# A change to a kernel

A Trainium2 kernel in raw Bass. Each change is traced through the code before it is run; then its result is given, and at the end why.

## The inputs

From the reference program:

~~~python
D_MODEL = 1024
BATCH = 1
SEQ = 256
DEPTH = 2
GRID_W = 64
CTX_LEN = 256
CHUNK = 128
A_GROUPS = 4
A_W = D_MODEL // 2
A_GROUP_DIM = A_W // A_GROUPS
B_HEAD_DIM = 64
B_W = D_MODEL // 2
B_HEADS = B_W // B_HEAD_DIM
WIN_H = 8
WIN_W = 16
MIX_IN = 2 * A_W + 3 * B_W
MIX_OUT = A_W + B_W
CONV_K = 31
CONV_W = D_MODEL
FFN = 4 * D_MODEL
N_EVEN = (DEPTH + 1) // 2
N_ODD = DEPTH // 2
EPS = 1e-6
NEG = -1e30
DEPTH_2 = 1
HEAD_DIM = 64
MOBA_HEADS = 8
DSA_HEADS = 8
N_HEADS = MOBA_HEADS + DSA_HEADS
MIX_WIDTH = N_HEADS * HEAD_DIM
MOBA_WIDTH = MOBA_HEADS * HEAD_DIM
DSA_WIDTH = DSA_HEADS * HEAD_DIM
MOBA_BLOCK = 256
MOBA_TOPK = 3
IDX_HEADS = 4
IDX_DIM = 64
DSA_TOPK_MAX = 256
N_BUCKETS = 32
MAX_DISTANCE = 4096
PEER_HEADS = 8
PEER_NKEYS = 128
PEER_EXPERTS = PEER_NKEYS * PEER_NKEYS
PEER_DKEY = 256
PEER_TOPK = 16
Q_CHUNK = 128
T_CHUNK = 128
PROJ_WIDTH = 3 * MOBA_WIDTH + 3 * DSA_WIDTH + IDX_HEADS * IDX_DIM + IDX_DIM + IDX_HEADS
_drawn_inputs = setup_inputs
def setup_inputs(seed=0):
    out = dict(first_inputs(seed))
    for name, value in second_inputs(seed + 1).items():
        if name != "x":
            out[name + "_2"] = value
    return out
def setup_inputs(seed=0):
    import zlib
    import numpy as np
    out = dict(_drawn_inputs(seed))
    spreads = {}
    factors = {'ln_v_g': 5.24,
     'b_sp': 2.967,
     'rpb': 8.0,
     'b_pw1': 8.0,
     'b_dw': 6.36,
     'ln_c_g': 4.646,
     'ln_c_b': 8.0,
     'b_pw2': 7.309,
     'b_ada_2': 3.113,
     'norm_attn_2': 6.692,
     'norm_ffn_2': 6.301,
     'norm_final_2': 2.798}
    for name, (base, spread) in spreads.items():
        noise = np.random.default_rng([zlib.crc32(name.encode()), seed]).standard_normal(out[name].shape)
        drawn = base * np.exp(spread * noise) if base else spread * noise
        out[name] = __import__('jax').numpy.asarray(drawn.astype(out[name].dtype))
    for name, factor in factors.items():
        out[name] = (out[name] * factor).astype(out[name].dtype)
    return out
~~~

## The kernel

This version passes the check below. Parts that the changes do not touch are left out, as marked.

~~~python
from contextlib import ExitStack
import concourse.bass as bass
from concourse import mybir
F32 = mybir.dt.float32
F32R = mybir.dt.float32r
U32 = mybir.dt.uint32
ALU = mybir.AluOpType
ACT = mybir.ActivationFunctionType
AX = mybir.AxisListType
NEG = -1e30
GONE = -3e38
EPS = 1e-6
SLOTS, MSLOTS = 4, 2
SPLITS = 3
COLS = [("c", 8), ("cc", 8), ("c2", 8), ("bm0", 48), ("bm1", 48), ("bm2", 48), ("ng", 32), ("lng", 4),
        ("bpw1", 16), ("wdw", 248), ("bdw", 8), ("lcg", 8), ("lcb", 8), ("bpw2", 8), ("na", 8), ("nf", 8), ("fg", 8)]
class Engine:
    def __init__(self, name, eng, sem):
        self.name, self.eng, self.sem, self.n, self.seen = name, eng, sem, 0, {}
    def wait(self, *marks):
        for m in marks:
            if m is None:
                continue
            if isinstance(m, list):
                self.wait(*m)
                continue
            key, sem, v = m
            if self.seen.get(key, 0) < v:
                self.eng.wait_ge(sem, v)
                self.seen[key] = v
    def did(self, ins):
        self.n += 1
        ins.then_inc(self.sem, 1)
        return (self.name, self.sem, self.n)
class Place:
    def __init__(self, ap, name=None, sem=None):
        self.ap, self.name, self.sem, self.n, self.free, self.here, self.read = ap, name, sem, 0, [], None, []
class Rota:
    def __init__(self, places):
        self.places, self.at = places, -1
    def next(self):
        self.at = (self.at + 1) % len(self.places)
        return self.places[self.at]
def program(nc, A, out):
    ctx = ExitStack()
    with ctx:
        def sb(name, shape, dt=F32):
            return ctx.enter_context(nc.sbuf_tensor(name, shape, dt))
        def sem(name):
            return ctx.enter_context(nc.semaphore(name))
        PE = Engine("pe", nc.tensor, sem("s_pe"))
        V = Engine("v", nc.vector, sem("s_v"))
        S = Engine("s", nc.scalar, sem("s_s"))
        G = Engine("g", nc.gpsimd, sem("s_g"))
        SP = Engine("sp", nc.sync, None)
        te, ve, se, ge = nc.tensor, nc.vector, nc.scalar, nc.gpsimd
# ... lines 57 to 59 left out
        HID = sb("HID", [128, 7168])
# ... lines 61 to 64 left out
        On = sb("On", [128, 512])
# ... lines 66 to 69 left out
        ident = sb("ident", [128, 128])
# ... lines 71 to 73 left out
        M = sb("M", [128, 4, 48])
        ab = sb("ab", [128, 6, 8])
        rr = sb("rr", [128, 2, 256])
        sums = sb("sums", [128, 64])
        g2row = sb("g2row", [128, 1024])
        identr = sb("identr", [128, 128], F32R)
        early = ctx.enter_context(ExitStack())
        def esb(name, shape, dt=F32):
            return early.enter_context(nc.sbuf_tensor(name, shape, dt))
        ring = sb("ring", [128, SLOTS + MSLOTS, 2048])
        hH, hL = esb("hH", [128, 8, 256], F32R), esb("hL", [128, 8, 256], F32R)
        XB = esb("XB", [128, 4096], F32R)
        XH = XB[:, 0:2048].rearrange("p (k t) -> p k t", k=8)
        XL = XB[:, 2048:4096].rearrange("p (k t) -> p k t", k=8)
        WB = esb("WB", [128, SPLITS, 2, 1024], F32R)
        def f(ap):
            return ap.bitcast(F32)
        col, at = {}, 0
# ... lines 92 to 94 left out
        banks = [ctx.enter_context(nc.psum_tensor(f"ps{i}", [128, 512], F32)) for i in range(8)]
        B8 = [Place(b) for b in banks]
        psum6, psum4 = Rota(B8[:6]), Rota(B8[:4])
        use4 = [False]
        def bank():
            return (psum4 if use4[0] else psum6).next()
        OB = B8[6:]
        slots = [Place(ring[:, i, :], f"slot{i}", sem(f"s_slot{i}")) for i in range(SLOTS + MSLOTS)]
        slots, mslots = Rota(slots[:SLOTS]), Rota(slots[SLOTS:])
        n_once = [0]
        def once(dst, src, eng=SP, *marks):
            n_once[0] += 1
            s = sem(f"s_once{n_once[0]}")
            eng.wait(*marks)
            eng.eng.dma_start(dst, src).then_inc(s, 16)
            return (f"once{n_once[0]}", s, 16)
        def load(src, ring=slots):
            p = ring.next()
            SP.wait(*p.free)
            assert p.n == 0 or p.free
            p.n += 16
            nc.sync.dma_start(p.ap, src).then_inc(p.sem, 16)
            p.here = (p.name, p.sem, p.n)
            p.free = []
            return p
# ... lines 120 to 125 left out
        m_id = G.did(ge.affine_select(out=ident[:], in_=ident[:], compare_op=ALU.not_equal, fill=1.0, base=0,
                                      pattern=[[-1, 128]], channel_multiplier=1))
# ... lines 128 to 146 left out
        def split_next():
# ... lines 148 to 164 left out
            E = G if pool_helps[0] and (u == 3 or (kind == "down" and u == 1)) else V
# ... lines 166 to 171 left out
        def take(name):
            while len(ready) < SPLITS and plan:
                split_next()
            got = ready.pop(0)
            assert got[0] == name
            rate[1] += rate[0]
            while rate[1] >= 1:
                rate[1] -= 1
                mods()
            PE.wait(got[4])
            return got[2], got[3], got[5]
        m_M = {}
# ... lines 184 to 235 left out
        units = mod_units()
        def mods(n=1):
            for _ in range(n):
                next(units, None)
        nb = [0]
        def rstd(p, scale=1.0):
            i = nb[0] % 2
            nb[0] += 1
            r = rr[:, i, :]
            t = V.did(ve.tensor_scalar(r, p.ap[:, 0:256], scale, EPS, ALU.mult, ALU.add))
            p.free = [t]
            S.wait(t)
            t = S.did(se.activation(r, r, ACT.Sqrt))
            V.wait(t)
            t = V.did(ve.reciprocal(r, r))
            return r, t
        sq_free = []
        def moments(src, marks):
            p = bank()
            S.wait(sq_free)
            for kt in range(8):
                S.wait(marks[kt])
                t = S.did(se.activation(sq[:, kt, :], src[:, kt, :], ACT.Square))
                PE.wait(t, m_onesn, *(p.free if kt == 0 else []))
                mm = te.matmul(p.ap[:, 0:256], onesn[:], sq[:, kt, :], start=(kt == 0), stop=(kt == 7))
            V.wait(PE.did(mm))
            return p
# ... lines 263 to 279 left out
        def norm_plain(src, marks, a, dst):
            r, t = rstd(moments(src, marks))
            V.wait(t)
            return [V.did(ve.scalar_tensor_tensor(out=dst[:, kt, :], in0=src[:, kt, :], scalar=a[:, kt:kt + 1],
                                                  in1=r, op0=ALU.mult, op1=ALU.mult)) for kt in range(8)]
        na = [0]
        def affine(layer, half, g, mark):
            i = na[0] % 6
            na[0] += 1
            V.wait(mark)
            t = V.did(ve.scalar_tensor_tensor(out=ab[:, i, :], in0=M[:, layer, 24 * half + 8:24 * half + 16], scalar=1.0,
                                              in1=g, op0=ALU.add, op1=ALU.mult))
            return ab[:, i, :], t, M[:, layer, 24 * half:24 * half + 8]
        def rows_of(name, outs, tiles=4):
            for m in range(tiles):
                wh, wl, place = take(name)
                for hi, lo, marks, use in outs:
                    p = bank()
                    PE.wait(*p.free)
                    for kt in range(8):
                        PE.wait(marks[kt])
                        c = slice(kt * 128, kt * 128 + 128)
                        te.matmul(p.ap[:, 0:256], wh[:, c], hi[:, kt, :], start=(kt == 0), stop=False)
                        te.matmul(p.ap[:, 0:256], wh[:, c], lo[:, kt, :], start=False, stop=False)
                        mm = te.matmul(p.ap[:, 0:256], wl[:, c], hi[:, kt, :], start=False, stop=(kt == 7))
                    t = PE.did(mm)
                    place.free = [t]
                    p.free = [use(m, p.ap[:, 0:256], t)]
        def toks_of(name, outs):
            bk = [(o, j, bank()) for o in outs for j in range(2)]
            for u in range(4):
                wh, wl, place = take(name)
                for (hi, lo, marks, use), j, p in bk:
                    PE.wait(*(p.free if u == 0 else []))
                    for i in range(2):
                        kt = 2 * u + i
# ... lines 316 to 324 left out
        turn = [0]
        def copy(dst, src, t, scale=None):
            turn[0] += 1
            if turn[0] % 2:
                S.wait(t)
                return S.did(se.activation(dst, src, ACT.Copy))
            V.wait(t)
            return V.did(ve.tensor_copy(dst, src))
# ... lines 333 to 336 left out
        t_p = [None, None]
        for kt in range(8):
            w = load(A["wm0"][kt], mslots if kt in (4, 5) else slots)
            V.wait(w.here, m_sc[0], t_c)
            S.wait(w.here, m_sc[1], t_p[kt % 2])
            if kt == 0:
                t_c = V.did(ve.tensor_scalar(sums_c, w.ap, sc3[:, 0, 0:1], None, ALU.mult))
                t = t_x = S.did(se.activation(sums_x, w.ap, ACT.Copy, scale=sc3[:, 1, 0:1]))
            else:
# ... lines 346 to 348 left out
                G.wait(t, t_x)
                t_x = t_p[kt % 2] = G.did(ge.tensor_tensor(sums_x, sums_x, prod[kt % 2], ALU.add))
            w.free = [t_c, t]
        def mod0(sums, t, row):
            p = bank()
            PE.wait(t, m_ones, *p.free)
            for j in range(16):
                mm = te.matmul(p.ap[:, j:j + 1], sums[:, j * 128:j * 128 + 128], ones[:, 0:1], start=True, stop=True)
            V.wait(PE.did(mm), m_cols)
            t = V.did(ve.tensor_tensor(M[:, row, 0:16], p.ap[:, 0:16], col["bm0"][:, 0:16], ALU.add))
            p.free = [t]
            return t
        m_M0 = mod0(sums_c, t_c, 0)
        a, t_a, b = affine(0, 0, col["ng"][:, 0:8], [m_M0, m_cols])
        h_m = norm(xT, [m_x] * 8, a, t_a, b, m_M0, hH, hL, x_stats)
        while len(ready) < SPLITS:
            split_next()
        m_c = once(cT[:], A["cxT"])
# ... lines 367 to 378 left out
        def use(j, ps, t):
            S.wait(t)
            t_gel[j] = S.did(se.activation(gel[:, j, :], ps, ACT.Gelu_apprx_tanh))
            return t_gel[j]
        toks_of("w_in", [(hH, hL, h_m, use)])
        t_u = []
        def use(m, ps, t):
            S.wait(t)
            t_u.append(S.did(se.activation(uT[:, m, :], ps, ACT.Gelu_apprx_tanh)))
            return t_u[-1]
        rows_of("w_in", [(hH, hL, h_m, use)])
        t_gn = []
        for j in range(2):
            gv = gel[:, j, :].rearrange("p (g c) -> p g c", g=4)
            sv = gsq.rearrange("p (g c) -> p g c", g=4)
            mu, var = sums[:, 48:52], sums[:, 52:56]
            V.wait(t_gel[j])
            V.wait(V.did(ve.tensor_reduce(mu, gv, AX.X, ALU.add)))
            V.wait(V.did(ve.tensor_scalar(mu, mu, 1.0 / 128, None, ALU.mult)))
            V.wait(V.did(ve.tensor_tensor(gv, gv, mu.unsqueeze(2).broadcast_to([128, 4, 128]), ALU.subtract)))
            V.wait(V.did(ve.tensor_tensor(sv, gv, gv, ALU.mult)))
            V.wait(V.did(ve.tensor_reduce(var, sv, AX.X, ALU.add)))
# ... lines 401 to 403 left out
            V.wait(t)
            V.wait(V.did(ve.reciprocal(var, var)))
            t_gn.append(V.did(ve.tensor_tensor(gv, gv, var.unsqueeze(2).broadcast_to([128, 4, 128]), ALU.mult)))
            V.wait(t_gn[-1])
        t_q = []
        def use(m, ps, t):
            t_q.append(copy(qT[:, m, :], ps, t))
            return t_q[-1]
        rows_of("w_in", [(hH, hL, h_m, use)])
        m_Mc = mod0(sums_x, t_x, 3)
        V.wait(m_Mc)
# ... lines 415 to 418 left out
        def keep(dst, marks, c=slice(0, 256)):
            def use(m, ps, t):
                marks.append(copy(dst[:, m, c], ps, t))
                return marks[-1]
            return use
        rows_of("w_in", [(hH, hL, h_m, keep(kT, t_k)), (XH, XL, hc_m, keep(kT, t_k, slice(256, 512)))])
        t_v = []
        toks_of("w_in", [(hH, hL, h_m, keep(vN[:, 0:2, :], t_v, slice(0, 512))),
                         (XH, XL, hc_m, keep(vN[:, 2:4, :], t_v, slice(0, 512)))])
        def to_cat(base, n, src, t):
            c = slice(n * 128, n * 128 + 128)
            s3 = src.rearrange("p (g c) -> p g c", g=4)
            S.wait(t)
            t = S.did(se.activation(XH[:, base:base + 4, c], s3, ACT.Copy))
            V.wait(t)
            t = V.did(ve.tensor_tensor(XL[:, base:base + 4, c], s3, f(XH[:, base:base + 4, c]), ALU.subtract))
            V.wait(t)
            return t
        t_cat = []
        for n in range(2):
            p = bank()
            PE.wait(t_gn[n], m_wsp, *p.free)
            for g in range(4):
                mm = te.matmul(p.ap[:, g * 128:g * 128 + 128], gel[:, n, g * 128:g * 128 + 128],
                               wsp[:, g * 128:g * 128 + 128], start=True, stop=True)
            t = PE.did(mm)
            V.wait(t, m_bsp, t_u)
            for g in range(4):
                t1 = V.did(ve.scalar_tensor_tensor(out=gsq[:, g * 128:g * 128 + 128], in0=p.ap[:, g * 128:g * 128 + 128],
                                                   scalar=col["lng"][:, g:g + 1], in1=bsp[:, g * 128:g * 128 + 128],
                                                   op0=ALU.mult, op1=ALU.add))
            p.free = [t1]
            V.wait(t1)
            t = V.did(ve.tensor_tensor(gm.rearrange("p (g c) -> p g c", g=4), gsq.rearrange("p (g c) -> p g c", g=4),
                                       uT[:, :, n * 128:n * 128 + 128], ALU.mult))
            t = to_cat(0, n, gm, t)
        t_cat.append(t)
        def attend(units, keys, q_of, k_of, v_of, score, base, marks, step=lambda: None):
            st, done = {}, []
            use4[0] = True
            PE.wait(m_id, marks)
            def head(i):
                n, h = units[i]
                nk = keys(n)
                p = bank()
                PE.wait(*p.free)
                t = PE.did(te.matmul(p.ap[:, 0:nk], q_of(n, h), k_of(h, nk), start=True, stop=True))
                Pb = P2[:, i % 2, 0:nk]
                prev = st.get(i - 2)
                V.wait(t, prev and prev["t_tr"])
                S.wait(t, prev and prev["t_tr"])
                ts = score(n, h, p.ap, Pb)
                p.free = list(ts)
                V.wait(ts)
                ng = sums[:, 16 + i % 16:17 + i % 16]
                t = V.did(ve.tensor_reduce(ng, Pb, AX.X, ALU.max, negate=True))
                S.wait(t)
                t = S.did(se.activation(Pb, Pb, ACT.Exp, bias=ng, accum_out=sums[:, 8 * n + h:8 * n + h + 1]))
                st[i] = {"t_p": t}
            def turned(i):
                n, h = units[i]
                nk = keys(n)
                p = bank()
                PE.wait(st[i]["t_p"], *p.free)
                for j in range(nk // 128):
                    mm = te.transpose(p.ap[:, j * 128:j * 128 + 128], P2[:, i % 2, j * 128:j * 128 + 128], ident[:])
                t = PE.did(mm)
                st[i]["t_tr"] = t
                eng = V if i % 2 else S
                eng.wait(t, st[i - 2]["t_o"] if i >= 2 else None)
                if i % 2:
                    t = V.did(ve.tensor_copy(PT2[:, i % 2, 0:nk], p.ap[:, 0:nk]))
                else:
                    t = S.did(se.activation(PT2[:, i % 2, 0:nk], p.ap[:, 0:nk], ACT.Copy))
                p.free = [t]
                st[i]["t_pt"] = t
            def summed(i):
                n, h = units[i]
                nj = keys(n) // 128
                o = B8[4 + 2 * n + h // 4]
                PE.wait(st[i]["t_pt"], *(o.free if h % 4 == 0 else []))
                for j in range(nj):
                    mm = te.matmul(o.ap[:, h % 4 * 128:h % 4 * 128 + 128], PT2[:, i % 2, j * 128:j * 128 + 128], v_of(h, j),
                                   start=(j == 0), stop=(j == nj - 1))
                t = PE.did(mm)
                st[i]["t_o"] = t
                if h == 7:
                    V.wait(t, st[i]["t_p"], done)
                    t1 = V.did(ve.reciprocal(sums[:, 8 * n:8 * n + 8], sums[:, 8 * n:8 * n + 8]))
                    V.wait(t1)
                    for q in range(2):
                        ov = B8[4 + 2 * n + q].ap.rearrange("p (a z) -> p a z", a=2)
                        o4 = On[:, q * 256:q * 256 + 256].rearrange("p (a z) -> p a z", a=2)
                        r4 = sums[:, 8 * n + 4 * q:8 * n + 4 * q + 4].rearrange("p (a b) -> p a b", a=2)
                        for b in range(2):
                            t1 = V.did(ve.tensor_tensor(o4[:, :, 64 * b:64 * b + 64], ov[:, :, 192 * b:192 * b + 64],
                                                        r4[:, :, b:b + 1].broadcast_to([128, 2, 64]), ALU.mult))
                        B8[4 + 2 * n + q].free = [t1]
                    p = bank()
                    PE.wait(t1, *p.free)
                    for j in range(4):
                        mm = te.transpose(p.ap[:, j * 128:j * 128 + 128], On[:, j * 128:j * 128 + 128], ident[:])
                    t = to_cat(base, n, p.ap, PE.did(mm))
                    p.free = [t]
                    done.append(t)
            for i in range(len(units) + 2):
                if i < len(units):
                    head(i)
                if 1 <= i <= len(units):
                    turned(i - 1)
                if i >= 2:
                    summed(i - 2)
                step()
            use4[0] = False
            return done
        V.wait(m_bias)
        bv = bias.rearrange("p (h n k) -> p h n k", h=8, n=2)
        def score(n, h, ps, Pb):
            t2 = S.did(se.activation(Pb[:, 256:512], ps[:, 256:512], ACT.Copy, scale=0.125))
            V.wait(t2)
            t1 = V.did(ve.scalar_tensor_tensor(out=Pb[:, 0:256], in0=ps[:, 0:256], scalar=0.125, in1=bv[:, h, n, :],
                                               op0=ALU.mult, op1=ALU.add))
            return [t1, t2]
        r0 = lambda h: 64 * (h % 2)
        t_cat += attend([(n, h) for n in range(2) for h in range(8)], lambda n: 512,
                        lambda n, h: qT[r0(h):r0(h) + 64, h // 2, n * 128:n * 128 + 128],
                        lambda h, nk: kT[r0(h):r0(h) + 64, h // 2, :],
                        lambda h, j: vN[:, j, h // 2 * 128:h // 2 * 128 + 128], score, 4, t_q + t_k + t_v,
                        mods)
        t_attn1 = V.n
        x_m = [m_x] * 8
        def residual(kt0, gate, m_g):
            def use(m, ps, t):
                kt = kt0 + m
                V.wait(t, m_g, x_m[kt])
                x_m[kt] = V.did(ve.scalar_tensor_tensor(out=xT[:, kt, :], in0=ps, scalar=gate[:, kt:kt + 1],
                                                        in1=xT[:, kt, :], op0=ALU.mult, op1=ALU.add))
                return x_m[kt]
            return use
        while (0, 2) not in m_M:
            mods()
        for b in range(2):
            rows_of("w_out", [(XH, XL, [t_cat] * 8, residual(4 * b, M[:, 0, 16:24], m_M[(0, 2)]))])
        relu = HID[:, 0:2048].rearrange("p (b m t) -> p b m t", b=2, m=4)
        def mlp(layer, g, w1, w2, mod_rate):
            a, t_a, b = affine(layer, 1, g, [m_M[(layer, 3)], m_M[(layer, 4)]])
            h_m = norm(xT, x_m, a, t_a, b, m_M[(layer, 3)], hH, hL)
            use4[0] = True
            rate[0] = mod_rate
            t_h = {}
# ... lines 569 to 571 left out
            def tail():
                if tails:
                    s, m, hi, lo, r, t = tails.pop(0)
                    S.wait(t)
                    t = S.did(se.activation(hi[:, m, :], r, ACT.Copy))
                    V.wait(t)
                    t_h[(s, m)] = V.did(ve.tensor_tensor(lo[:, m, :], r, f(hi[:, m, :]), ALU.subtract))
            def down(s):
                hi = XB[:, 2048 * (s % 2):2048 * (s % 2) + 1024].rearrange("p (m t) -> p m t", m=4)
                lo = XB[:, 2048 * (s % 2) + 1024:2048 * (s % 2) + 2048].rearrange("p (m t) -> p m t", m=4)
                for u in range(4):
                    wh, wl, place = take(w2)
                    if u == 0:
                        tail()
                    o = B8[4 + u]
                    for i in range(2):
                        out_ = o.ap[:, 256 * i:256 * i + 256]
                        if s == 0 and i == 0:
                            PE.wait(*o.free)
                        for k in range(4):
                            PE.wait(t_h[(s, k)])
                            c = slice(k * 256 + i * 128, k * 256 + i * 128 + 128)
                            te.matmul(out_, wh[:, c], hi[:, k, :], start=(s == 0 and i == 0 and k == 0), stop=False,
                                      skip_group_check=True)
                            te.matmul(out_, wh[:, c], lo[:, k, :], start=False, stop=False, skip_group_check=True)
                            mm = te.matmul(out_, wl[:, c], hi[:, k, :], start=False, stop=(s == 7 and k == 3),
                                           skip_group_check=True)
                    t = PE.did(mm)
                    place.free = [t]
# ... lines 601 to 605 left out
            for s in range(8):
                hi = XB[:, 2048 * (s % 2):2048 * (s % 2) + 1024].rearrange("p (m t) -> p m t", m=4)
                lo = XB[:, 2048 * (s % 2) + 1024:2048 * (s % 2) + 2048].rearrange("p (m t) -> p m t", m=4)
                def use(m, ps, t):
                    r = relu[:, s % 2, m, :]
                    S.wait(t, down_done.get(s - 2), t_h.get((s - 2, m)))
                    t_ps = S.did(se.activation(r, ps, ACT.Relu))
                    G.wait(t_ps)
                    t = G.did(ge.tensor_tensor(r, r, r, ALU.mult))
                    tail()
                    tails.append((s, m, hi, lo, r, t))
                    return t_ps
                rows_of(w1, [(hH, hL, h_m, use)])
                if s:
                    down(s - 1)
            down(7)
            use4[0] = False
            rate[0] = 0
        while (0, 4) not in m_M:
            mods()
        mlp(0, col["ng"][:, 8:16], "ff1_0", "ff2_0", 0.6)
        m_bias2 = once(bias[:], A["bias2"], SP, ("v", V.sem, t_attn1))
        a, t_a, b = affine(1, 0, col["ng"][:, 16:24], [m_M[(1, 1)]])
        h_m = norm(xT, x_m, a, t_a, b, m_M[(1, 0)], hH, hL)
        yp = HID[:, 0:8 * 288].rearrange("p (k t) -> p k t", k=8)
        sg = HID[:, 2304:2304 + 1024].rearrange("p (m t) -> p m t", m=4)
# ... lines 632 to 639 left out
        wdw = col["wdw"].rearrange("p (k c) -> p k c", k=31)
        pool_helps[0] = False
        rate[0] = 0
        ON_V, ON_POOL, ON_PE = (1, 2, 3, 4), (0,), (5, 6, 7)
        def conv_v(kt):
            V.wait(g_m[kt])
            t = V.did(ve.tensor_scalar(yc[:, kt, :], yp[:, kt, 0:256], wdw[:, 0, kt:kt + 1], col["bdw"][:, kt:kt + 1],
                                       ALU.mult, ALU.add))
            yield True
            for k in range(1, 31):
                V.wait(t)
                t = V.did(ve.scalar_tensor_tensor(out=yc[:, kt, :], in0=yp[:, kt, k:k + 256], scalar=wdw[:, k, kt:kt + 1],
                                                  in1=yc[:, kt, :], op0=ALU.mult, op1=ALU.add))
                if k == 30:
                    y_m[kt] = t
                yield k < 30
        chains, begun = [], set()
        def pump(n):
            for _ in range(n):
                for kt in ON_V:
                    if len(chains) < 2 and kt not in begun and g_m[kt] is not None:
                        begun.add(kt)
                        chains.append(conv_v(kt))
                if not chains:
                    return
                c = chains.pop(0)
                if next(c):
                    chains.append(c)
        def conv_pool(kt):
            G.wait(g_m[kt])
            G.wait(G.did(ge.tensor_scalar(yc[:, kt, :], yp[:, kt, 0:256], wdw[:, 0, kt:kt + 1], col["bdw"][:, kt:kt + 1],
                                          ALU.mult, ALU.add)))
            for k in range(1, 31):
                G.wait(G.did(ge.tensor_scalar(ctmp, yp[:, kt, k:k + 256], wdw[:, k, kt:kt + 1], None, ALU.mult)))
                t = G.did(ge.tensor_tensor(yc[:, kt, :], yc[:, kt, :], ctmp, ALU.add))
                G.wait(t)
            y_m[kt] = t
        taken = [0]
        def use(m, ps, t):
            i = taken[0]
            taken[0] += 1
            kt = i // 2
            if i % 2 == 0:
                S.wait(t, g_m[kt - 4] if kt >= 4 else None)
                g_m[kt] = None
                sig[kt] = S.did(se.activation(sg[:, kt % 4, :], ps, ACT.Sigmoid, bias=col["bpw1"][:, 8 + kt:9 + kt]))
                pump(4)
                return sig[kt]
            V.wait(t, sig[kt], t_pad)
            t = V.did(ve.scalar_tensor_tensor(out=yp[:, kt, 15:271], in0=ps, scalar=col["bpw1"][:, kt:kt + 1],
                                              in1=sg[:, kt % 4, :], op0=ALU.add, op1=ALU.mult))
            g_m[kt] = t
            if kt in ON_POOL:
                conv_pool(kt)
            pump(4)
            return t
# ... lines 696 to 701 left out
        for kt in ON_PE:
            p = bank()
            PE.wait(g_m[kt], *p.free)
            for k in range(31):
                d, nd = nd % 8, nd + 1
                S.wait(dfree[d], m_id)
                t = S.did(se.activation(dg[:, d, :], ident[:], ACT.Copy, scale=wdw[:, k, kt:kt + 1]))
                PE.wait(t)
# ... lines 710 to 717 left out
        order = sorted(range(8), key=lambda k: (k in ON_PE, k in ON_V, k))
        for i, kt in enumerate(order):
            PE.wait(y_m[kt], *(p.free if i == 0 else []))
            mm = te.matmul(p.ap[:, 0:256], onesn[:], yc[:, kt, :], start=(i == 0), stop=(i == 7))
        V.wait(PE.did(mm), y_m)
        for kt in range(8):
            y_m[kt] = V.did(ve.tensor_tensor(yc[:, kt, :], yc[:, kt, :], p.ap[:, 0:256], ALU.subtract))
        p.free = [y_m[7]]
# ... lines 726 to 740 left out
            def use(m, ps, t):
                kt = 4 * b + m
                S.wait(t, t_gb)
                t = S.did(se.activation(tmp[:, kt, :], ps, ACT.Identity, bias=ab[:, 4, kt:kt + 1], scale=M[:, 1, 16 + kt:17 + kt]))
                V.wait(t, x_m[kt])
                x_m[kt] = V.did(ve.tensor_tensor(xT[:, kt, :], xT[:, kt, :], tmp[:, kt, :], ALU.add))
                return t
# ... lines 748 to 755 left out
        h_m = norm(xT, x_m, a, t_a, b, m_M[(2, 0)], hH, hL)
# ... lines 757 to 770 left out
        def use(m, ps, t):
            if m < 2:
                t_iq.append(copy(iq[:, m, :], ps, t))
                return t_iq[-1]
            S.wait(t)
            t1 = S.did(se.activation(sq[:, 0, :], ps, ACT.Square))
            t2 = S.did(se.activation(ik, ps, ACT.Copy))
            t_iq.append(t2)
            q = bank()
            PE.wait(t1, *q.free)
            V.wait(PE.did(te.matmul(q.ap[:, 0:256], onesn[:], sq[:, 0, :], start=True, stop=True)))
            r, t = rstd(q, 8.0)
            V.wait(t, t2)
            t_iq.append(V.did(ve.tensor_tensor(ik, ik, r, ALU.mult)))
            return t2
# ... lines 786 to 801 left out
        def pick(n):
            nk = 128 * (n + 1)
            for h in range(4):
# ... lines 805 to 814 left out
                if h:
                    V.wait(V.did(ve.tensor_tensor(sco[:, 0:nk], sco[:, 0:nk], tmp[:, 0:nk], ALU.add)))
            G.wait(("v", V.sem, V.n))
            t = G.did(ge.affine_select(out=sco[:, 0:nk], in_=sco[:, 0:nk], compare_op=ALU.is_ge, fill=NEG, base=n * 128,
                                       pattern=[[-1, nk]], channel_multiplier=1))
# ... lines 820 to 838 left out
        def score(n, h, ps, Pb):
            nk = 128 * (n + 1)
            return [V.did(ve.scalar_tensor_tensor(out=Pb, in0=ps[:, 0:nk], scalar=0.125, in1=b2[:, h, 256 - nk:256],
                                                  op0=ALU.mult, op1=ALU.add))]
        order = [(n, h) for n in range(2) for h in range(8)]
        t_pick = []
        picks = (None for n in range(2) for _ in pick(n))
        def pick_on():
            next(picks, None)
            next(picks, None)
# ... lines 849 to 852 left out
        for _ in picks:
            pass
        def score(n, h, ps, Pb):
            nk = 128 * (n + 1)
            V.wait(V.did(ve.scalar_tensor_tensor(out=Pb, in0=ps[:, 0:nk], scalar=0.125, in1=b2[:, 8 + h, 256 - nk:256],
                                                 op0=ALU.mult, op1=ALU.add)))
            return [V.did(ve.tensor_tensor(Pb, Pb, pen[:, n, 0:nk], ALU.add))]
# ... lines 860 to 869 left out
        h_m = norm(xT, x_m, a, t_a, b, m_M[(2, 3)], hH, hL)
        hN = cT.rearrange("p k t -> p (k t)").rearrange("p (j c) -> p j c", j=2)
# ... lines 872 to 877 left out
        st = af[:, 0:256].rearrange("p (j k) -> p j k", j=16)
# ... lines 879 to 899 left out
        spent = [("v", V.sem, V.n), ("s", S.sem, S.n), ("pe", PE.sem, PE.n)]
        for eng in (V, S, G):
            eng.wait(*spent)
        pool_helps[0] = False
        t_io = G.did(ge.iota(io16, pattern=[[1, 16]], base=0, channel_multiplier=0, allow_small_or_imprecise_dtypes=True))
        diag_free = [None] * 8
        dn = [0]
        t_eu, t_g, t_sc = {}, {}, {}
        def scores(n, q):
            p = bank()
            PE.wait(t_pq, m_sub, *p.free)
            for k in range(4):
                j = 4 * q + k
                mm = te.matmul(p.ap[:, k * 128:k * 128 + 128], pq[:, j, n * 128:n * 128 + 128], subk[:, j, :],
                               start=True, stop=True)
            S.wait(PE.did(mm))
            t = S.did(se.activation(sS[n][:, 4 * q:4 * q + 4, :], p.ap.rearrange("p (k n) -> p k n", k=4), ACT.Copy))
            p.free = [t]
            t_sc[(n, q)] = t
        def best16(vals, idx, src, work):
            V.wait(V.did(ve.max(vals[:, 0:8], src)))
            V.did(ve.max_index(idx[:, 0:8], vals[:, 0:8], src))
            V.wait(V.did(ve.match_replace(work, vals[:, 0:8], src, GONE)))
            V.wait(V.did(ve.max(vals[:, 8:16], work)))
            t = V.did(ve.max_index(idx[:, 8:16], vals[:, 8:16], work))
            V.wait(t)
            return t
        def route(n, h):
            V.wait(t_sc[(n, h // 2)])
            for j in (2 * h, 2 * h + 1):
                best16(st[:, j, :], ix[:, j, :], sS[n][:, j, :], wk)
                V.wait(V.did(ve.tensor_copy(ixf[:, j, :], ix[:, j, :])))
                yield
            c3 = cand.rearrange("p (a b) -> p a b", a=16)
            V.wait(V.did(ve.tensor_tensor(c3, st[:, 2 * h, :].unsqueeze(2).broadcast_to([128, 16, 16]),
                                          st[:, 2 * h + 1, :].unsqueeze(1).broadcast_to([128, 16, 16]), ALU.add)))
            V.wait(t_g.get("last"))
            yield
# ... lines 938 to 945 left out
            for s in range(2):
                yield
                V.wait(V.did(ve.tensor_tensor(eq, io16.unsqueeze(1).broadcast_to([128, 16, 16]),
                                              pf[:, s, :].unsqueeze(2).broadcast_to([128, 16, 16]), ALU.is_equal)))
                V.wait(V.did(ve.tensor_tensor(eq, eq, ixf[:, 2 * h + s, :].unsqueeze(1).broadcast_to([128, 16, 16]), ALU.mult)))
                V.wait(V.did(ve.tensor_reduce(ef[:, s, :], eq, AX.X, ALU.add)))
            V.wait(V.did(ve.scalar_tensor_tensor(out=e1, in0=ef[:, 0, :], scalar=128.0, in1=ef[:, 1, :],
                                                 op0=ALU.mult, op1=ALU.add)))
            V.wait(t_gath.get(h))
            t_eu[(n, h)] = V.did(ve.tensor_copy(eu[:, h, :], e1))
            V.wait(t_g["last"])
            V.wait(V.did(ve.reciprocal(zs[:, h:h + 1], zs[:, h:h + 1])))
            t_g[(n, h)] = V.did(ve.tensor_scalar(ge_[:, h, :], ge_[:, h, :], zs[:, h:h + 1], None, ALU.mult))
            V.wait(t_g[(n, h)])
        routes = (None for n in range(2) for h in range(8) for _ in route(n, h))
        def routed(n, h):
            while (n, h) not in t_eu:
                next(routes, None)
        t_gath = {}
        LOT = 2
        def gather(n, h, k0):
            got = []
            G.wait(t_eu[(n, h)])
            for k in range(k0, k0 + LOT):
                r = rows.next()
                G.wait(*r.free)
                r.n += 16
                nc.gpsimd.indirect_dma_start(r.ap, None, A["uv"], bass.IndirectOffsetOnAxis(ap=eu[:, h, k:k + 1], axis=0))\
                    .then_inc(r.sem, 16)
                r.here = (r.name, r.sem, r.n)
                got.append(r)
            return got
        def dot(n, h, k0, got):
            V.wait(t_nat)
            for i, r in enumerate(got):
                V.wait(r.here)
                t = V.did(ve.tensor_tensor_reduce(r.ap[:, 0:1024], r.ap[:, 0:1024], hN[:, n, :], 1.0, 0.0, ALU.mult, ALU.add,
                                                  dots[:, h, k0 + i:k0 + i + 1]))
            t_gath[h] = t
            S.wait(t)
            t = S.did(se.activation(dots[:, h, k0:k0 + LOT], dots[:, h, k0:k0 + LOT], ACT.Gelu))
            return t
        def mix(n, h, k0, got, t):
            V.wait(t, t_g[(n, h)])
            t = V.did(ve.tensor_tensor(wts[:, h, k0:k0 + LOT], dots[:, h, k0:k0 + LOT], ge_[:, h, k0:k0 + LOT], ALU.mult))
            V.wait(t)
            for i, r in enumerate(got):
                d = dn[0] % 8
                dn[0] += 1
                V.wait(diag_free[d])
                t = V.did(ve.tensor_scalar(diag[:, d, :], ident[:], wts[:, h, k0 + i:k0 + i + 1], None, ALU.mult))
                PE.wait(t, r.here)
                first, last = h == 0 and k0 + i == 0, h == 7 and k0 + i == 15
                for q in range(2):
                    o = out_ps[n][q]
                    if first:
                        PE.wait(*o.free)
                    mm = te.matmul(o.ap[:, :], diag[:, d, :], r.ap[:, 1024 + q * 512:1536 + q * 512], start=first, stop=last)
                t = PE.did(mm)
                diag_free[d] = t
                r.free = [t]
            return t
        def finish(n, t):
            V.wait(t, m_g2row, t_nat, m_nf)
            for q in range(2):
                c = slice(q * 512, q * 512 + 512)
                t = V.did(ve.tensor_tensor(hN[:, n, c], out_ps[n][q].ap[:, :], g2row[:, c], ALU.mult))
            V.wait(t)
            t = V.did(ve.tensor_tensor(xN[:, n, :], xN[:, n, :], hN[:, n, :], ALU.add))
            V.wait(t)
            ms = sums[:, 62 + n:63 + n]
            t = V.did(ve.tensor_tensor_reduce(junk, xN[:, n, :], xN[:, n, :], 1.0 / 1024, EPS, ALU.mult, ALU.add, ms))
            S.wait(t)
            t = S.did(se.activation(ms, ms, ACT.Sqrt))
            V.wait(t)
            V.wait(V.did(ve.reciprocal(ms, ms)))
            t = V.did(ve.scalar_tensor_tensor(out=xN[:, n, :], in0=xN[:, n, :], scalar=ms, in1=nfrow, op0=ALU.mult, op1=ALU.mult))
            return once(out[0, n * 128:n * 128 + 128, :], xN[:, n, :], SP, t)
        rows = Rota([])
        def add_row(ap, free):
            i = len(rows.places)
            assert free
            rows.places.append(Place(ap, f"row{i}", sem(f"s_row{i}")))
            rows.places[-1].free = free
        lots = [(n, h, k0) for n in range(2) for h in range(8) for k0 in range(0, 16, LOT)]
        queue = []
        def ask():
            n, h, k0 = lots.pop(0)
            routed(n, h)
            queue.append((n, h, k0, gather(n, h, k0)))
        t_pq, t_nat = [], []
        for s in range(4):
            def use(m, ps, t):
                t_pq.append(copy(pq[:, 4 * s + m, :], ps, t))
                return t_pq[-1]
            rows_of("wq", [(hH, hL, h_m, use)])
            scores(0, s)
            if s == 0:
                routed(0, 0)
                G.wait(m_id)
                m_idr = G.did(ge.tensor_copy(identr[:], ident[:]))
                continue
            if s == 1:
                at = slots.at - 2
            for _ in range(LOT):
                p = slots.places[at % len(slots.places)]
                at += 1
                add_row(p.ap, p.free)
            ask()
        for q in range(4):
            scores(1, q)
        for j in range(2):
            for q in range(2):
                p = bank()
                PE.wait(m_idr, *p.free)
                for k in range(4):
                    PE.wait(h_m[4 * q + k])
                    o = p.ap[:, k * 128:k * 128 + 128]
                    te.matmul(o, hH[:, 4 * q + k, j * 128:j * 128 + 128], identr[:], start=True, stop=False)
                    mm = te.matmul(o, hL[:, 4 * q + k, j * 128:j * 128 + 128], identr[:], start=False, stop=True)
                t = copy(hN[:, j, q * 512:q * 512 + 512], p.ap[:, :], PE.did(mm))
                p.free = [t]
                t_nat.append(t)
        spent = [("pe", PE.sem, PE.n), ("v", V.sem, V.n), ("s", S.sem, S.n)]
        early.close()
        xN = sb("xN", [128, 2, 1024])
        for i in range(6):
            add_row(sb(f"row{i}", [128, 2048])[:], spent)
        for eng in (V, S):
            eng.wait(*spent)
        for j in range(2):
            for q in range(2):
                p = bank()
                PE.wait(*p.free)
                for k in range(4):
                    PE.wait(x_m[4 * q + k])
                    mm = te.transpose(p.ap[:, k * 128:k * 128 + 128], xT[:, 4 * q + k, j * 128:j * 128 + 128], ident[:])
                t = copy(xN[:, j, q * 512:q * 512 + 512], p.ap[:, :], PE.did(mm))
                p.free = [t]
                t_nat.append(t)
        use4[0] = True
        out_ps = B8[4:6], B8[6:8]
        pending, fin = [], []
        def behind():
            n, h, k0, got, t = pending.pop(0)
            t = mix(n, h, k0, got, t)
            if h == 7 and k0 == 16 - LOT:
                fin.append(finish(n, t))
        while lots or queue or pending:
            if lots:
                n, h, k0 = lots[0]
                ask()
                if len(t_eu) < 8 * n + h + 3:
                    next(routes, None)
            if queue and (len(queue) > 4 or not lots):
                g = queue.pop(0)
                pending.append((*g, dot(*g)))
            if pending and (len(pending) > 1 or not queue):
                behind()
        SP.wait(*fin)
def kernel(**inputs):
    import numpy as np
    import concourse.bacc as bacc
    from concourse.bass_utils import run_bass_kernel_spmd
    x = {k: np.asarray(v) for k, v in inputs.items()}
    def column(v):
        return v.reshape(-1, 128).T
    def streamed(w):
        n = w.shape[1] // 512
        return np.ascontiguousarray(w.reshape(4, 2, 128, n, 512).transpose(3, 0, 2, 1, 4).reshape(4 * n, 128, 1024)
                                    .reshape(n, 2, 2, 128, 1024).transpose(0, 1, 3, 2, 4).reshape(2 * n, 128, 2048))
    def tiled(w, c=256):
        k, n = w.shape
        return np.ascontiguousarray(w.reshape(k // 128, 128, n // c, c).transpose(2, 1, 0, 3).reshape(n // c, 128, k // 128 * c))
    def units(w):
        return np.ascontiguousarray(w.reshape(4, 2, 128, 6, 1024).transpose(3, 0, 2, 1, 4).reshape(24, 128, 2048))
    def channels(v):
        return np.ascontiguousarray(v[0].T.reshape(8, 128, 256).transpose(1, 0, 2))
    arr = {}
    arr["cols"] = np.ascontiguousarray(np.concatenate([
        column(x["c"][0]), column(x["c_ctx"]), column(x["c_2"][0]),
        column(x["b_mod"][0]), column(x["b_mod"][1]), column(x["b_ada_2"][0]),
        column(x["norm_g"]), column(x["ln_v_g"][0]), column(x["b_pw1"][0]), column(x["w_dw"][0]),
        column(x["b_dw"][0]), column(x["ln_c_g"][0]), column(x["ln_c_b"][0]), column(x["b_pw2"][0]),
        column(x["norm_attn_2"][0]), column(x["norm_ffn_2"][0]), column(x["final_g"])], axis=1))
    arr["xT"] = channels(x["x"])
    arr["cxT"] = channels(x["ctx"])
    arr["wm0"] = np.ascontiguousarray(x["w_mod"][0][:, 0:2048].reshape(8, 128, 2048))
    arr["um0"] = units(x["w_mod"][0])[8:]
    arr["um1"] = units(x["w_mod"][1])
    arr["um2"] = units(x["w_ada_2"][0])
    arr["g2b"] = np.ascontiguousarray(x["b_ada_2"][0, 5120:6144])
    def blocks(w, kinds):
        return np.concatenate([(tiled if k == "r" else streamed)(w[:, 512 * i:512 * i + 512]) for i, k in enumerate(kinds)])
    arr["w_in"] = blocks(x["w_in"][0], "rtrrt")
    arr["wspT"] = np.ascontiguousarray(x["w_sp"][0].transpose(2, 0, 1).reshape(128, 512))
# ... lines 1142 to 1169 left out
    arr["bias2"] = np.ascontiguousarray(b2.transpose(1, 0, 2).reshape(128, 4096))
    nc = bacc.Bacc("TRN2", target_bir_lowering=False, num_devices=1)
    aps = {k: nc.dram_tensor(f"in_{k}", v.shape, mybir.dt.from_np(v.dtype), kind="ExternalInput").ap() for k, v in arr.items()}
    out = nc.dram_tensor("out_0", (1, 256, 1024), F32, kind="ExternalOutput").ap()
# ... lines 1174 to 1177 left out
~~~

## The check

Each version is built for the chip and then run in the instruction-level simulator with its race detector on. The run must end, and the outputs must be finite and agree with the reference within bounds. A version can fail by a data race, a semaphore race, a deadlock, NaN or inf, wrong values, a read of memory that it has not written, or a refusal by the build. The simulator fills memory that was never written with NaN and refuses most reads of bytes that still belong to an earlier tile.

## Change 1, to the kernel above

~~~diff
--- before.py
+++ after.py
@@ -454,7 +454,7 @@
             t = to_cat(0, n, gm, t)
         t_cat.append(t)
         def attend(units, keys, q_of, k_of, v_of, score, base, marks, step=lambda: None):
-            st, done = {}, []
+            st, done, due = {}, [], []
             use4[0] = True
             PE.wait(m_id, marks)
             def head(i):
@@ -502,33 +502,40 @@
                                    start=(j == 0), stop=(j == nj - 1))
                 t = PE.did(mm)
                 st[i]["t_o"] = t
-                if h == 7:
-                    V.wait(t, st[i]["t_p"], done)
-                    t1 = V.did(ve.reciprocal(sums[:, 8 * n:8 * n + 8], sums[:, 8 * n:8 * n + 8]))
-                    V.wait(t1)
-                    for q in range(2):
-                        ov = B8[4 + 2 * n + q].ap.rearrange("p (a z) -> p a z", a=2)
-                        o4 = On[:, q * 256:q * 256 + 256].rearrange("p (a z) -> p a z", a=2)
-                        r4 = sums[:, 8 * n + 4 * q:8 * n + 4 * q + 4].rearrange("p (a b) -> p a b", a=2)
-                        for b in range(2):
-                            t1 = V.did(ve.tensor_tensor(o4[:, :, 64 * b:64 * b + 64], ov[:, :, 192 * b:192 * b + 64],
-                                                        r4[:, :, b:b + 1].broadcast_to([128, 2, 64]), ALU.mult))
-                        B8[4 + 2 * n + q].free = [t1]
-                    p = bank()
-                    PE.wait(t1, *p.free)
-                    for j in range(4):
-                        mm = te.transpose(p.ap[:, j * 128:j * 128 + 128], On[:, j * 128:j * 128 + 128], ident[:])
-                    t = to_cat(base, n, p.ap, PE.did(mm))
-                    p.free = [t]
-                    done.append(t)
+                return t if h == 7 else None
+            def out(i, t):
+                n = units[i][0]
+                V.wait(t, st[i]["t_p"], done)
+                t1 = V.did(ve.reciprocal(sums[:, 8 * n:8 * n + 8], sums[:, 8 * n:8 * n + 8]))
+                V.wait(t1)
+                for q in range(2):
+                    ov = B8[4 + 2 * n + q].ap.rearrange("p (a z) -> p a z", a=2)
+                    o4 = On[:, q * 256:q * 256 + 256].rearrange("p (a z) -> p a z", a=2)
+                    r4 = sums[:, 8 * n + 4 * q:8 * n + 4 * q + 4].rearrange("p (a b) -> p a b", a=2)
+                    for b in range(2):
+                        t1 = V.did(ve.tensor_tensor(o4[:, :, 64 * b:64 * b + 64], ov[:, :, 192 * b:192 * b + 64],
+                                                    r4[:, :, b:b + 1].broadcast_to([128, 2, 64]), ALU.mult))
+                    B8[4 + 2 * n + q].free = [t1]
+                p = bank()
+                PE.wait(t1, *p.free)
+                for j in range(4):
+                    mm = te.transpose(p.ap[:, j * 128:j * 128 + 128], On[:, j * 128:j * 128 + 128], ident[:])
+                t = to_cat(base, n, p.ap, PE.did(mm))
+                p.free = [t]
+                done.append(t)
             for i in range(len(units) + 2):
                 if i < len(units):
                     head(i)
                 if 1 <= i <= len(units):
                     turned(i - 1)
+                if due:
+                    out(*due.pop())
                 if i >= 2:
-                    summed(i - 2)
+                    t = summed(i - 2)
+                    if t:
+                        due.append((i - 2, t))
                 step()
+            out(*due.pop())
             use4[0] = False
             return done
         V.wait(m_bias)
@@ -1033,39 +1040,66 @@
             n, h, k0 = lots.pop(0)
             routed(n, h)
             queue.append((n, h, k0, gather(n, h, k0)))
-        t_pq, t_nat = [], []
+        def dotted():
+            g = queue.pop(0)
+            pending.append((*g, dot(*g)))
+        def behind():
+            n, h, k0, got, t = pending.pop(0)
+            t = mix(n, h, k0, got, t)
+            if h == 7 and k0 == 16 - LOT:
+                fin.append(finish(n, t))
+        def more_rows():
+            for _ in range(LOT):
+                at[0] += 1
+                p = slots.places[at[0] % len(slots.places)]
+                add_row(p.ap, p.free)
+            ask()
+        t_pq, t_nat, pending, fin, at = [], [], [], [], []
+        use4[0] = True
+        out_ps = B8[4:6], B8[6:8]
+        G.wait(m_id)
+        m_idr = G.did(ge.tensor_copy(identr[:], ident[:]))
         for s in range(4):
             def use(m, ps, t):
                 t_pq.append(copy(pq[:, 4 * s + m, :], ps, t))
-                return t_pq[-1]
+                t = t_pq[-1]
+                if s == 1 and (0, 0) not in t_eu:
+                    next(routes)
+                    next(routes)
+                if (s, m) == (1, 3):
+                    at.append(slots.at - 3)
+                    routed(0, 0)
+                    more_rows()
+                if (s, m) in ((2, 1), (3, 1)):
+                    more_rows()
+                if (s, m) == (3, 0):
+                    dotted()
+                if (s, m) == (3, 2):
+                    behind()
+                    dotted()
+                if (s, m) == (3, 3):
+                    ask()
+                return t
             rows_of("wq", [(hH, hL, h_m, use)])
             scores(0, s)
-            if s == 0:
-                routed(0, 0)
-                G.wait(m_id)
-                m_idr = G.did(ge.tensor_copy(identr[:], ident[:]))
+            if s:
                 continue
-            if s == 1:
-                at = slots.at - 2
-            for _ in range(LOT):
-                p = slots.places[at % len(slots.places)]
-                at += 1
-                add_row(p.ap, p.free)
-            ask()
+            for j in range(2):
+                for q in range(2):
+                    p = bank()
+                    PE.wait(m_idr, *p.free)
+                    for k in range(4):
+                        PE.wait(h_m[4 * q + k])
+                        o = p.ap[:, k * 128:k * 128 + 128]
+                        te.matmul(o, hH[:, 4 * q + k, j * 128:j * 128 + 128], identr[:], start=True, stop=False)
+                        mm = te.matmul(o, hL[:, 4 * q + k, j * 128:j * 128 + 128], identr[:], start=False, stop=True)
+                    t = copy(hN[:, j, q * 512:q * 512 + 512], p.ap[:, :], PE.did(mm))
+                    p.free = [t]
+                    t_nat.append(t)
+        behind()
+        ask()
         for q in range(4):
             scores(1, q)
-        for j in range(2):
-            for q in range(2):
-                p = bank()
-                PE.wait(m_idr, *p.free)
-                for k in range(4):
-                    PE.wait(h_m[4 * q + k])
-                    o = p.ap[:, k * 128:k * 128 + 128]
-                    te.matmul(o, hH[:, 4 * q + k, j * 128:j * 128 + 128], identr[:], start=True, stop=False)
-                    mm = te.matmul(o, hL[:, 4 * q + k, j * 128:j * 128 + 128], identr[:], start=False, stop=True)
-                t = copy(hN[:, j, q * 512:q * 512 + 512], p.ap[:, :], PE.did(mm))
-                p.free = [t]
-                t_nat.append(t)
         spent = [("pe", PE.sem, PE.n), ("v", V.sem, V.n), ("s", S.sem, S.n)]
         early.close()
         xN = sb("xN", [128, 2, 1024])
@@ -1083,23 +1117,14 @@
                 t = copy(xN[:, j, q * 512:q * 512 + 512], p.ap[:, :], PE.did(mm))
                 p.free = [t]
                 t_nat.append(t)
-        use4[0] = True
-        out_ps = B8[4:6], B8[6:8]
-        pending, fin = [], []
-        def behind():
-            n, h, k0, got, t = pending.pop(0)
-            t = mix(n, h, k0, got, t)
-            if h == 7 and k0 == 16 - LOT:
-                fin.append(finish(n, t))
         while lots or queue or pending:
-            if lots:
+            if lots and len(queue) + len(pending) < 6:
                 n, h, k0 = lots[0]
                 ask()
                 if len(t_eu) < 8 * n + h + 3:
                     next(routes, None)
-            if queue and (len(queue) > 4 or not lots):
-                g = queue.pop(0)
-                pending.append((*g, dot(*g)))
+            if queue and (len(queue) + len(pending) == 6 or not lots):
+                dotted()
             if pending and (len(pending) > 1 or not queue):
                 behind()
         SP.wait(*fin)
~~~

### Trace

1. The hunks.
- a. `attend` gains `due`; the `h == 7` block moves into `out(i, t)`, issued one trip later. Touches `sums`, `On`, `B8[4..7]`, the `psum4` rota, `XH`/`XL`.
- b. New helpers `dotted`, `more_rows`; `behind`, `use4[0] = True`, `out_ps` and the `identr` copy move ahead of the `wq` loop.
- c. `use` in the `wq` loop routes, lends `slots` as rows, gathers, dots and mixes; `at` starts at `slots.at - 3`.
- d. The `hN` block moves to just after `scores(0, 0)`; `behind(); ask()` follow the loop.
- e. The final loop is limited to 6 lots in flight.

2. Hunk a, order of issue. `summed(7)` runs on trip 9, `out(7)` on trip 10 after `head(10)` and `turned(9)`, before `summed(8)`. `summed(15)` runs on trip 17 and `out(15)` after the loop; `due` holds one entry at each pop. Does `out(7)` lose its inputs? It reads `sums[:, 0:8]` and banks 4, 5. Heads 8 to 10 write `sums[:, 8:11]` and `sums[:, 24:27]`; `summed(8)` writes bank 6. These are disjoint. `V.wait(t, st[i]["t_p"], done)` is kept, and `done` still guards the rewrite of `On`. The bank in `out` comes from `bank()` with `PE.wait(t1, *p.free)`, and each `free` is set before the next `bank()`. Every mark waited on was issued earlier, so no cycle forms. This hunk holds.

3. Hunk b, banks. `bank()` now rotates over 0 to 3 and each user waits on `p.free`. `use` runs while `rows_of` holds a bank, but route, dot and mix call no `bank()` in the printed lines. `mix` first writes banks 4, 5 after `PE.wait(*o.free)` with `start=first`; no other matmul starts in those banks while the group is open. `identr`: `G.wait(m_id)` precedes the copy, `PE.wait(m_idr, ...)` the read.

4. Hunk d. `hN` aliases `cT`; its write moves earlier but stays behind `eng.wait(*spent)` on V and S. `dot` does `V.wait(t_nat)` and all four marks exist from s = 0. The first `next(routes)` comes at (1, 0) and needs `t_sc[(0, 0)]`, set at s = 0. `route(0, 1)` uses the same key. Head 2 is first asked in the final loop, after all scores.

5. Lent slots. With 16 `wq` takes and `SPLITS = 3`, take k has split units up to k + 2. The passing code lends `slots.at - 2` and `slots.at - 1` after take 7 (splits to 9), then `slots.at` and `slots.at + 1` after take 11 (splits to 13). The new code lends `at - 2`, `at - 1` in `use` at (1, 3), also after take 7, and `at`, `at + 1` at (2, 1), after take 9 (splits to 11). Is the slot lent at (2, 1) already split, with `p.free` filled? `split_next` is left out, so this cannot be settled from the printed lines. The third lending at (3, 1) wraps to `at + 2 = at - 2` mod 4, the first pair again, under new names row4, row5 and new semaphores, with the slot's old `p.free`. That needs the rota run by hand.

6. The rota. `Rota([])` starts at -1 and `next` does `(at + 1) % len(places)`.
- (1, 3): 2 places; lot A (k0 = 0) takes rows 0, 1.
- (2, 1): 4 places; lot B takes rows 2, 3.
- (3, 0): `dotted()` dots A; pending = [A].
- (3, 1): 6 places; lot C (k0 = 4) takes (3 + 1) % 6 = 4 and 5.

With `SLOTS = 4`, rows 4, 5 are the same bytes as rows 0, 1.

7. Correction check on step 6: is the slot ring really 4 long? `slots, mslots = Rota(slots[:SLOTS]), Rota(slots[SLOTS:])` gives 4 places, yet the passing code also lends six (s = 1, 2, 3, two each) with `at % len(slots.places)`, and its queue holds lots on all six with no dot before them. With 4 places its third gather would overwrite lot A, and it passes. So `slots.places` must hold more than four by then; `mslots` and the lines 861 to 899 region are partly left out, and the lengthening is not printed. With six places the sequence `at - 2 .. at + 3` is distinct, and the aliasing of step 6 is withdrawn. The new index sequence is the same six in the same order: `at[0] += 1` from `slots.at - 3` gives `slots.at - 2` first.

8. Timing of the lending with six places. The passing code's lending of `at - 2 .. at + 3` by take 15 implies that all loads were issued by then. The load depth sits in `split_next`, left out. What is printed: `add_row` has `assert free`, `load` has `assert p.n == 0 or p.free` and sets `p.free = []`, and `gather` does `G.wait(*r.free)`. A slot lent while loaded and unsplit stops the build. A slot lent and then loaded again would race. The second pair moves from splits-to-13 to splits-to-11, the third from splits-to-15 (take 15) to take 13, which also has splits to 15. One unit is half a `load` of 2048 columns (`WB` holds 1024), so units 10, 11 form one slot, 12, 13 the next, 14, 15 the last. The third pair is safe on this count; the second is the open point.

9. Row reuse.
- (3, 2): `behind()` mixes A and sets `r.free = [t]` on rows 0, 1; `dotted()` dots B.
- (3, 3): `ask()`, lot D takes (5 + 1) % 6 = 0 and 1, waiting on A's matmuls.
- After the loop `behind()` mixes B, then lot E takes rows 2, 3 behind B's marks.
- Six rows are added (12 places, at = 3). State: queue [C on 4, 5; D on 0, 1; E on 2, 3], pending empty.

10. Final loop, first trip. 3 < 6, so `ask()` for lot F (k0 = 10): `rows.next()` gives (3 + 1) % 12 = 4, then 5. Those rows hold lot C, still in the queue, neither dotted nor mixed. Is anything in the way? `G.wait(*r.free)` waits on the slot's old marks from `add_row`, already met for C; `gather` never clears `free`, and it does not wait on `r.here`. So F's `indirect_dma_start` writes rows 4, 5 with nothing ordering it after C's write. The Trainium skill, DMA: Bandwidth & Descriptors, states that DMAs on one queue are not ordered and only the completion semaphore orders them. `G.wait(t_eu[(0, 0)])` was seen long before and adds nothing. `r.here` then becomes 32, so `dot(C)` would wait for both and read F's rows. This rests on printed lines only: six `add_row` calls before, six after.

11. Does the same event show first as a semaphore race? Two DMAs share `s_row4`, but the only wait is for 32, the full count of both, so no ambiguous wait arises.

12. Weighing. The overwrite of rows 4, 5 in step 10 occurs on every schedule: two unordered DMA writes to the same SBUF bytes, with wrong values following. The assert of step 8 could stop the build earlier but depends on unseen lines. Steps 2 to 4 close. The forecast is a data race.

Verdict before the run: it fails with a data race (chance of passing: 4 in 100).

### Result

The version failed with a data race.

~~~text
RaceCondition: Single-core race (core 0)
WRITE(ring) without proper synchronization with prior op WRITE(ring) that updates s_row4 to 16, but this WRITE only waited on s_row4 >= 0. Both are SDMA packets (numbered per (queue, engine) ring, over the whole run, in the order their producers registered them): prior is packets on SWDGE queue 0 (qPoolDynamic) engines 0,1,2,3,4,5,6,7,8,9,10,11,12,13,14,15 (#4 on engine 0); current is packets on SWDGE queue 0 (qPoolDynamic) engines 0,1,2,3,4,5,6,7,8,9,10,11,12,13,14,15 (#10 on engine 0): same ring (engine 0), but no packet from #4 up to (not including) #10 carries DMB or WB, and a bit on the l [cut]
Prior Instruction I-11837 :  PL DMACopy out=[dt.float32@ring_set:[[12288, 128], [1, 2048]]] in=[dt.float32@in_uv_set:[[2048, 16384], [1, 2048]], dt.uint32@acc_set+1812:[[2048, 128], [1, 1]], R[Pool_last_index_11835]] queue=qPoolDynamic mode=Copy oob_is_err=True cce_op=AluOpType.bypass single_packet=False ant_dge_precooked=False  update:S[s_row4]+=16
Current Instruction I-12013 :  PL DMACopy out=[dt.float32@ring_set:[[12288, 128], [1, 2048]]] in=[dt.float32@in_uv_set:[[2048, 16384], [1, 2048]], dt.uint32@acc_set+1818:[[2048, 128], [1, 1]], R[Pool_last_index_12011]] queue=qPoolDynamic mode=Copy oob_is_err=True cce_op=AluOpType.bypass single_packet=False ant_dge_precooked=False  update:S[s_row4]+=16
~~~

## Trying a fix

Step 10 found it: on s_row4, #4 is lot C's first gather and #10 lot F's; index offsets 1812 and 1818 are columns k = 4 and 10. The rota must put the new rows before C's; moving `rows.at` alone would next reuse D's rows.

~~~diff
--- before.py
+++ after.py
@@ -1104,4 +1104,6 @@
         early.close()
         xN = sb("xN", [128, 2, 1024])
+        rows.places = rows.places[rows.at + 1:] + rows.places[:rows.at + 1]
+        rows.at = len(rows.places) - 1
         for i in range(6):
             add_row(sb(f"row{i}", [128, 2048])[:], spent)
~~~

The rota becomes 4, 5, 0, 1, 2, 3, then 6 to 11. F, G and H take the new rows; the lot after them takes C's after C is mixed, and so on in queue order. Six lots fill twelve rows, and the limit of six holds. Names and space stay as they were. A later fault hidden by the first, perhaps in scratch space declared in left-out lines, is the remaining risk, a small one. Chance of passing: 88 in 100.

The patched version passed the check.

The run confirms that, with the rota turned before the append, every gather finds a free row; the patched version was not run on a chip. It cures the fault: no wait is added, all twelve rows serve, and nothing of the change is given up. `more_rows` also appends, which is safe only because `rows.at` stands on the last place at each of its three calls; turning the rota there too would remove that dependence.

## Why change 1 failed

The rule comes from the code: `rows.next()` returns the next index whether or not a lot still holds that row, and for the row itself `gather` waits only on `r.free`, which only `add_row` and `mix` set. Before the change `rows.at` was 5, the last place, at the append, so row 6 came next.

A chip would be harmed (not run): `dot` for k0 = 4 would wait for 32, that is until the gathers of k0 = 4 and k0 = 10 had both written the same bytes, so at least one of the two lots would work on the other's data.

The trace in hindsight. Step 10 decided it, from the rota state of step 9; both hold.

One claim each in steps 5 and 6 was false, while the rota run of step 6 is true: "the first pair again" and "rows 4, 5 are the same bytes as rows 0, 1". The bytes are distinct: the first race reported is the one between k0 = 4 and k0 = 10, and the patched version gathers into the same lent slots in the same order (`slots.at - 2` first) and passes. Step 7 withdrew the aliasing because the passing code lends six slots while its queue holds all of them; the lines that lengthen `slots.places` are left out, so the count of six is likely, not printed.

Step 8 rested on the left-out `split_next`. Its doubt is settled by the runs: `assert free` did not fire, and the patched version lends at the same points and passes.

To carry over. When a change adds places to a round-robin of buffers while the index may stand elsewhere than on the last place, run the index by hand through a full turn and check that each place handed out is new or has had its `free` mark set by its last reader.
